# A change to a kernel

A Trainium2 kernel in raw Bass. Each change is traced through the code before it is run; then its result is given, and at the end why.

## The inputs

From the reference program:

~~~python
D_MODEL = 1024
BATCH = 1
SEQ = 1024
DEPTH = 2
CHUNK = 64
N_META = 16
DA_HEADS = 4
DA_HEAD_DIM = 64
DA_QK_W = DA_HEADS * 2 * DA_HEAD_DIM
DA_V_W = DA_HEADS * 2 * DA_HEAD_DIM
SW_HEADS = 8
SW_KV_HEADS = 2
SW_GROUP = SW_HEADS // SW_KV_HEADS
SW_HEAD_DIM = 64
SW_Q_W = SW_HEADS * SW_HEAD_DIM
SW_KV_W = SW_KV_HEADS * SW_HEAD_DIM
WINDOW = 128
WIN_CHUNKS = WINDOW // CHUNK
N_BUCKETS = 32
MAX_DISTANCE = 128
N_BIAS_HEADS = DA_HEADS + SW_HEADS
D_FF = ((8 * D_MODEL // 3 + 255) // 256) * 256
OFF_AK = DA_QK_W
OFF_AV = 2 * DA_QK_W
OFF_BQ = OFF_AV + DA_V_W
OFF_BK = OFF_BQ + SW_Q_W
OFF_BV = OFF_BK + SW_KV_W
OFF_GA = OFF_BV + SW_KV_W
OFF_GB = OFF_GA + D_MODEL
D_IN = OFF_GB + D_MODEL
ALPHA = (2 * DEPTH) ** 0.25
BETA = (8 * DEPTH) ** -0.25
LN_EPS = 1e-5
RMS_EPS = 1e-5
Q_BLOCK = 128
NEG_INF = -1e30
kernel_name = 'hybrid_diffattn_swa_sinks_streaming_encoder'
_drawn_inputs = setup_inputs
def setup_inputs(seed: int = 0) -> dict:
    key = jax.random.key(seed)
    ks = jax.random.split(key, 24)
    def nrm(k, shape, scale):
        return jax.random.normal(k, shape, jnp.float32) * scale
    return {
        'x': nrm(ks[0], (BATCH, SEQ, D_MODEL), 1.0),
        'meta_tokens': nrm(ks[1], (N_META, D_MODEL), 1.0),
        'ln_in_g': 1.0 + nrm(ks[2], (D_MODEL,), 0.05),
        'ln_in_b': nrm(ks[3], (D_MODEL,), 0.05),
        'rel_bias': nrm(ks[4], (N_BUCKETS, N_BIAS_HEADS), 0.5),
        'w_in': nrm(ks[5], (DEPTH, D_MODEL, D_IN), D_MODEL ** -0.5),
        'lambda_q1': nrm(ks[6], (DEPTH, DA_HEAD_DIM), 0.1),
        'lambda_k1': nrm(ks[7], (DEPTH, DA_HEAD_DIM), 0.1),
        'lambda_q2': nrm(ks[8], (DEPTH, DA_HEAD_DIM), 0.1),
        'lambda_k2': nrm(ks[9], (DEPTH, DA_HEAD_DIM), 0.1),
        'subln_g': 1.0 + nrm(ks[10], (DEPTH, 2 * DA_HEAD_DIM), 0.05),
        'sinks': nrm(ks[11], (DEPTH, SW_HEADS), 0.5),
        'w_proj_a': nrm(ks[12], (DEPTH, DA_V_W, D_MODEL), BETA * DA_V_W ** -0.5),
        'w_proj_b': nrm(ks[13], (DEPTH, SW_Q_W, D_MODEL), BETA * SW_Q_W ** -0.5),
        'w_out': nrm(ks[14], (DEPTH, D_MODEL, D_MODEL), BETA * D_MODEL ** -0.5),
        'ln1_g': 1.0 + nrm(ks[15], (DEPTH, D_MODEL), 0.05),
        'ln1_b': nrm(ks[16], (DEPTH, D_MODEL), 0.05),
        'w_ffn_in': nrm(ks[17], (DEPTH, D_MODEL, 2 * D_FF), D_MODEL ** -0.5),
        'w_ffn_out': nrm(ks[18], (DEPTH, D_FF, D_MODEL), BETA * D_FF ** -0.5),
        'ln2_g': 1.0 + nrm(ks[19], (DEPTH, D_MODEL), 0.05),
        'ln2_b': nrm(ks[20], (DEPTH, D_MODEL), 0.05),
    }
def setup_inputs(seed=0):
    import zlib
    import numpy as np
    out = dict(_drawn_inputs(seed))
    spreads = {}
    factors = {'meta_tokens': 2.742,
     'lambda_q1': 64.0,
     'lambda_k1': 8.0,
     'lambda_q2': 8.0,
     'lambda_k2': 8.0,
     'subln_g': 8.0,
     'sinks': 35.375}
    for name, (base, spread) in spreads.items():
        noise = np.random.default_rng([zlib.crc32(name.encode()), seed]).standard_normal(out[name].shape)
        drawn = base * np.exp(spread * noise) if base else spread * noise
        out[name] = __import__('jax').numpy.asarray(drawn.astype(out[name].dtype))
    for name, factor in factors.items():
        out[name] = (out[name] * factor).astype(out[name].dtype)
    return out
~~~

## The kernel

This version passes the check below. Parts that the changes do not touch are left out, as marked.

~~~python
import math
import numpy as np
import concourse.bass as bass
from concourse import mybir
F32 = mybir.dt.float32
F32R = mybir.dt.float32r
ALU = mybir.AluOpType
ACT = mybir.ActivationFunctionType
P = 128
DEPTH = 2
D = 1024
KT = D // P
META = 16
SEQ = 1024
TOK = META + SEQ
CHUNK = 64
DA_HEADS, SW_HEADS, SW_KV = 4, 8, 2
HD = 64
D_FF = 2816
FT = D_FF // P
FGROUPS = (8, 8, 6)
ALPHA = (2 * DEPTH) ** 0.25
LN_EPS = 1e-5
RMS_EPS = 1e-5
NEG = -1e30
N_BUCKETS, MAX_DISTANCE = 32, 128
N_BIAS = DA_HEADS + SW_HEADS
CH = [(0, 348), (348, 346), (694, 346)]
NCH = len(CH)
CW = 348
V_SLABS = 7
DA_SLABS = 8
SW_SLABS = 3
M_SLABS = 3 * KT
O_SLABS = KT
S_DA = V_SLABS
S_SW = S_DA + DA_SLABS
S_M = S_SW + SW_SLABS
S_O = S_M + M_SLABS
S_F = S_O + O_SLABS
SLABS = S_F + sum(2 * n + KT for n in FGROUPS)
TILES = 1 + SEQ // P
Q0 = [0] + [META + P * t for t in range(TILES - 1)]
NQ = [META] + [P] * (TILES - 1)
HEADS = DA_HEADS + SW_HEADS // SW_KV
BOFF = TOK - 1
BW = TOK + P
WOFF, WW = 2 * P + META, 3 * P + META
DCOL = TOK - P
SWD, SWF, SWD1, SWN, SWW = 64, 192, 208, 336, 352
SWP = 64
PC_LAM, PC_SUB, PC_SINK, PC_G1, PC_B1, PC_G2, PC_B2 = 0, 1, 2, 10, 18, 26, 34
NPAR = 42
class Lin:
    def __init__(self, c=0, t=()):
        self.c, self.t = c, tuple(t)
    def __add__(self, n):
        return Lin(self.c + n, self.t)
    def __mul__(self, n):
        return Lin(self.c * n, [(r, k * n) for r, k in self.t])
    def value(self):
        e = self.c
        for r, k in self.t:
            e = r * k + e
        return e
def at_least(n):
    return n.value() if isinstance(n, Lin) else n
def past(n):
    return at_least(n + 1)
class Groups:
    def __init__(self, n, beside):
        self.bank = [4 if i in beside else i % 6 for i in range(n)]
        self.total = [self.bank.count(b) for b in range(6)]
    def before(self, b, g):
        return self.bank[:g].count(b)
    def uses(self, L, b, g, per=0, reg=None):
        t = [(L, self.total[b])]
        if reg is not None:
            t.append((reg, self.before(b, g + per) - self.before(b, g)))
        return Lin(self.before(b, g), t)
    def at(self, L, g, per=0, reg=None):
        b = self.bank[g]
        assert reg is None or b == self.bank[g + per]
        count = Lin(g, [(L, len(self.bank))] + ([(reg, per)] if reg is not None else []))
        return count, b, self.uses(L, b, g, per, reg)
G_DA, G_M = 3 * S_DA, 3 * S_M
G_O = G_M + 12 * KT
G_F = G_O + 3 * O_SLABS
GR = Groups(3 * SLABS + 3 * KT, range(G_DA, G_M))
def is_da(hh):
    return hh < DA_HEADS
def p_cols(hh, i):
    if is_da(hh):
        return 0, Q0[i] + NQ[i]
    return (SWP + SWD, SWP + SWD + META) if i == 0 else (SWP + (SWD if i == 1 else 0), SWP + SWD1)
def blocks(hh, i):
    if is_da(hh):
        return [(META + P * j, P, 1 + j, 0) for j in range(i)] + [(0, META, 0, 0)]
    if i == 0:
        return [(SWP + SWD, META, 0, m) for m in range(2)]
    before = [(0, P, i - 1, m) for m in range(2) if i >= 2]
    return before + [(SWP + SWD, P, i, m) for m in range(2)] + [(SWP + SWF, META, 0, m) for m in range(2)]
def batches(hh, i):
    return -(-len(blocks(hh, i)) // 4)
def runs(bl, b0):
    out = []
    for j in range(b0, min(b0 + 4, len(bl))):
        if out and out[-1][2] == bl[j][1]:
            out[-1][1] = j + 1
        else:
            out.append([j, j + 1, bl[j][1]])
    return out
TRB = [0]
# ... lines 114 to 116 left out
def term(reg, per):
    return [(reg, per)] if reg is not None else []
def slabn(L, s, per=0, reg=None):
    return Lin(s, [(L, SLABS)] + term(reg, per))
def tile(L, hh, i, reg=None):
    return Lin(TILES * hh + i, [(L, HEADS * TILES)] + term(reg, 2 * TILES))
def da_tile(L, hh, i, reg=None):
    return Lin(TILES * hh + i, [(L, DA_HEADS * TILES)] + term(reg, 2 * TILES))
def sw_tile(L, hh, i):
    return Lin(TILES * (hh - DA_HEADS) + i, [(L, (HEADS - DA_HEADS) * TILES)])
def transposed(L, hh, i, reg=None):
    return Lin(TRB[TILES * hh + i] + TILES * hh + i,
               [(L, TRB[-1] + HEADS * TILES)] + term(reg, TRB[2 * TILES] + 2 * TILES))
def p_transposed(L, st, n, reg):
    return transposed(L, *st[n], reg) + (-1 if n else 0)
def o_transposed(L, st, n, reg):
    if n + 1 < len(st):
        return p_transposed(L, st, n + 1, reg) + batches(*st[n + 1])
    return transposed(L, *st[n], reg) + batches(*st[n])
def apar(hh, i):
    return (TILES * hh + i) % 2
def ppar(hh, i):
    return (TILES * hh + i) % 3
def steps(hhs):
    return [(hh, i) for hh in hhs for i in range(TILES)]
def fill(hh, i):
    if is_da(hh):
        return [divmod(i, NCH)] if i < 6 else []
    return [(0, (i - 1) // 2)] if hh < HEADS - 1 and i in (1, 3, 5) else []
def fill_slab(hh):
    return S_DA + 2 * hh if is_da(hh) else S_SW + hh - DA_HEADS
def fill_group(L, hh, so, c, reg):
    return GR.at(L, 3 * (fill_slab(hh) + so) + c, 12 if reg is not None else 0, reg)
def ln_steps():
    return [(c if c < NCH else None, c - 1 if c else None) for c in range(NCH + 1)]
def bucket_onehot():
    half, exact = N_BUCKETS // 2, N_BUCKETS // 4
    d = np.arange(BW) - BOFF
    n = np.abs(d)
    large = exact + (np.log(np.maximum(n, 1).astype(np.float32) / np.float32(exact))
                     / np.float32(math.log(MAX_DISTANCE / exact)) * np.float32(half - exact)).astype(np.int32)
    b = np.where(d > 0, half, 0) + np.where(n < exact, n, np.minimum(large, half - 1))
    return (np.arange(N_BUCKETS)[:, None] == b[None, :]).astype(np.float32)
def build(nc, xT, wst, par, lnin, lamv, table, onehot, eye, outT):
    def sem(name):
        return nc.alloc_semaphore(name)
    top = [2176]
    def place(name, shape, dt=F32, at=None):
        o = top[0] if at is None else at
        end = o + -(-4 * int(np.prod(shape[1:])) // 32) * 32
        if at is None:
            top[0] = end
        return nc.alloc_sbuf_tensor_at(name, shape, dt, offset=o), end
    xhi, _ = place("xhi", [P, KT, TOK], F32R)
    xlo, g0 = place("xlo", [P, KT, TOK], F32R)
    ghi, _ = place("ghi", [P, KT, TOK], F32R)
    glo, g1 = place("glo", [P, KT, TOK], F32R)
# ... lines 174 to 190 left out
    T, _ = place("T", [P, 2, TOK])
# ... lines 192 to 207 left out
    SQ, STD, RSTD, HALF = 0, 4 * CW, 5 * CW, 3 * CW
    scb = [nc.alloc_psum_tensor(f"scores{m}", [P, 2 * 512], F32) for m in range(2)]
    bank = [scb[b // 2][:, 512 * (b % 2):512 * (b % 2) + 512] for b in range(4)]
    bank += [nc.alloc_psum_tensor(f"bank{i}", [P, 512], F32)[:, :] for i in range(4, 8)]
    TB, OB = bank[6], bank[7]
    turning = [bank[6], bank[5]]
    brows = nc.dram_tensor("brows", [N_BIAS, BW], F32, kind="Internal").ap()
    drep = nc.dram_tensor("drep", [DA_HEADS, P, BW], F32, kind="Internal").ap()
    wrep = nc.dram_tensor("wrep", [SW_HEADS, P, WW], F32, kind="Internal").ap()
    raw_landed = [sem("raw_landed0"), sem("raw_landed1")]
    whi_ready, wlo_ready, group_ready = sem("whi_ready"), sem("wlo_ready"), sem("group_ready")
    bank_free = [sem(f"bank_free{i}") for i in range(6)]
    vtr_ready, vtr_used = sem("vtr_ready"), sem("vtr_used")
    bias_landed = [sem("bias_landed0"), sem("bias_landed1")]
    sbias_landed = [sem("sbias_landed0"), sem("sbias_landed1")]
    scores_ready, scores_used, part_max, nmx_ready = (
        sem("scores_ready"), sem("scores_used"), sem("part_max"), sem("nmx_ready"))
    exp_ready, sink_exp, den_ready, recip_ready, coef_ready, a_ready = (
        sem("exp_ready"), sem("sink_exp"), sem("den_ready"), sem("recip_ready"), sem("coef_ready"),
        sem("a_ready"))
    tr_ready, tr_evac, av_ready, sq_o, ms_ready, rms_ready, o_ready = (
        sem("tr_ready"), sem("tr_evac"), sem("av_ready"), sem("sq_o"), sem("ms_ready"), sem("rms_ready"),
        sem("o_ready"))
    at_clear, pad_ready, cur_ready = sem("at_clear"), sem("pad_ready"), sem("cur_ready")
    ghi_ready, g_ready, gmid_ready, merged = sem("ghi_ready"), sem("g_ready"), sem("gmid_ready"), sem("merged")
    hhi_ready, h_ready, y_ready = sem("hhi_ready"), sem("h_ready"), sem("y_ready")
    acc_done, mean_ready, xc_ready, sq_ready, sq_summed, std_ready, rstd_ready = (
        sem("acc_done"), sem("mean_ready"), sem("xc_ready"), sem("sq_ready"), sem("sq_summed"), sem("std_ready"),
        sem("rstd_ready"))
    xn_ready, xf_ready, xhi_ready, x_ready = sem("xn_ready"), sem("xf_ready"), sem("xhi_ready"), sem("x_ready")
    in_landed = [sem(f"in_landed{c}") for c in range(NCH)]
    par_landed, brow_landed, rep_landed, out_landed = (
        sem("par_landed"), sem("brow_landed"), sem("rep_landed"), sem("out_landed"))
    cst_ready, lam_sum, lam_exp, lam_ready, brow_psum, brow_ready, mask_ready = (
        sem("cst_ready"), sem("lam_sum"), sem("lam_exp"), sem("lam_ready"), sem("brow_psum"), sem("brow_ready"),
        sem("mask_ready"))
    pe_waits, dve_waits, pool_waits = sem("pe_waits"), sem("dve_waits"), sem("pool_waits")
    BACC = 1 + NCH * KT
    MACC = 1 + NCH * (KT - 1)
    block = nc.Block()
    block.__enter__()
    @block.sync
    def _(sp):
        for dst, src in ((ident, eye), (parb, par), (lng, lnin), (tab, table), (oh, onehot)):
            sp.dma_start(dst[:], src).then_inc(par_landed, 16)
        sp.dma_start(lamb[:], lamv.partition_broadcast(P)).then_inc(par_landed, 16)
        for c, (c0, cw) in enumerate(CH):
            sp.dma_start(y[:, :, c0:c0 + cw], xT[:, :, c0:c0 + cw]).then_inc(in_landed[c], 16)
        sp.dma_start(wraw[:, 0], wst[0]).then_inc(raw_landed[0], 16)
        sp.dma_start(wraw[:, 1], wst[1]).then_inc(raw_landed[1], 16)
        sp.wait_ge(brow_ready, 1)
        sp.dma_start(brows, brow[:]).then_inc(brow_landed, 16)
        sp.wait_ge(brow_landed, 16)
        for h in range(DA_HEADS):
            sp.dma_start(drep[h], brows[h].partition_broadcast(P)).then_inc(rep_landed, 16)
        for h in range(SW_HEADS):
            sp.dma_start(wrep[h], brows[DA_HEADS + h, BOFF - WOFF:BOFF - WOFF + WW].partition_broadcast(P)) \
                .then_inc(rep_landed, 16)
# ... lines 266 to 269 left out
                    .then_inc(raw_landed[j], 16)
        sp.wait_ge(wlo_ready, at_least(DEPTH * SLABS - 1))
        sp.dma_start(wraw[:, 0], wst[DEPTH * SLABS]).then_inc(raw_landed[0], 16)
        sp.wait_ge(xf_ready, 24 * (2 * DEPTH + 1))
        sp.dma_start(outT, y[:, :, META:TOK]).then_inc(out_landed, 16)
        sp.wait_ge(out_landed, 16)
    @block.tensor
    def _(pe):
        X, G = (xhi, xlo), (ghi, glo)
        for primed in (group_ready, scores_ready, tr_ready):
            pe.sem_inc(primed, 1)
        def group(src, k0, nk, slot, c, g, tiles=None):
            _, b, uses = g
            c0, cw = CH[c]
            pe.wait_ge(bank_free[b], past(uses))
            hi, lo = src
            for k in range(k0, k0 + nk):
                if tiles is not None:
                    pe.wait_ge(tiles[0], at_least(tiles[1] + (k + 1)))
                    pe.sem_inc(pe_waits, 1)
                for n, (w, x) in enumerate(((whi, hi), (whi, lo), (wlo, hi))):
                    mm = pe.matmul(bank[b][:, 0:cw], w[:, slot, k], x[:, k, c0:c0 + cw],
                                   start=(k == k0 and n == 0), stop=(k == k0 + nk - 1 and n == 2))
            mm.then_inc(group_ready, 1)
        def layer_norm(n):
            def mean(c):
                c0, cw = CH[c]
                if c:
                    pe.wait_ge(xc_ready, at_least(n * 24 + 8 * c))
                if not n.t:
                    pe.wait_ge(in_landed[c], 16)
                    for k in range(KT):
                        mm = pe.matmul(OB[:, 0:cw], ones[:, :], y[:, k, c0:c0 + cw], start=(k == 0),
                                       stop=(k == KT - 1))
                    mm.then_inc(mean_ready, 1)
                    return
                pe.wait_ge(acc_done, at_least(n * BACC + (MACC + c + 1 - BACC)))
                pe.matmul(OB[:, 0:cw], ones[:, :], acc[:, c0:c0 + cw], start=True, stop=True) \
                    .then_inc(mean_ready, 1)
            mean(0)
            for c, (_, cw) in enumerate(CH):
                for k in range(KT):
                    e = 8 * c + k
                    if k == KT - 1 and c + 1 < NCH:
                        mean(c + 1)
                    pe.wait_ge(sq_ready, at_least(n * 24 + (e + 1)))
                    if k == 0 and c:
                        pe.wait_ge(std_ready, at_least(n * 3 + c))
                    pe.matmul(TB[:, 0:cw], ones[:, :], scr[:, SQ + (e % 4) * CW:SQ + (e % 4) * CW + cw],
                              start=(k == 0), stop=(k == KT - 1)).then_inc(sq_summed, 1)
        def scores(L, hh, i, reg):
# ... lines 321 to 323 left out
            for m in range(2):
                rows = slice(HD * m, HD * m + HD)
                q = Q[rows, qp, q0:q0 + nq]
                if t.c or m:
                    pe.wait_ge(scores_used, past(t * 2 + (m - 1)))
                    if i == 0:
                        pe.sem_inc(pe_waits, 1)
                if is_da(hh):
                    for k0 in range(0, q0 + nq, 512):
# ... lines 333 to 350 left out
        def out_transpose(L, st, n, reg):
            hh, i = st[n]
            nq, use = NQ[i], o_transposed(L, st, n, reg)
            pe.wait_ge(tr_evac, past(use + (-1)))
            pe.wait_ge(o_ready, past(tile(L, hh, i, reg) + 1))
            if i == 0:
                pe.sem_inc(pe_waits, 1)
            pe.transpose(turning[use.c % 2][:, 0:nq], osb[0:nq, :], ident[0:nq, 0:nq]).then_inc(tr_ready, 1)
        def transposes(L, st, n, reg):
# ... lines 360 to 363 left out
            else:
                pe.wait_ge(exp_ready, at_least(t * 2 + 2))
            if not is_da(hh) and i >= 2:
                pe.wait_ge(pad_ready, at_least(Lin(1, [(L, 1)])))
            for b0 in range(0, len(bl), 4):
                use = p_transposed(L, st, n, reg) + b0 // 4
                pe.wait_ge(tr_evac, past(use + (-1 if n or b0 else 0)))
                if i == 0:
                    pe.sem_inc(pe_waits, 1)
                for j, (col, nk, _, m) in enumerate(bl[b0:b0 + 4]):
                    mm = pe.transpose(turning[use.c % 2][0:nk, P * j:P * j + nq],
                                      pr[ppar(hh, i)][0:nq, m, col:col + nk], ident[0:nq, 0:nq])
                mm.then_inc(tr_ready, 1)
        def values(L, st, n, reg):
# ... lines 378 to 380 left out
            pe.wait_ge(o_ready, past(t))
            pe.sem_inc(pe_waits, 1)
            if is_da(hh):
                if i == 0:
                    pe.wait_ge(at_clear, at_least(Lin(1, [(L, 1)])))
                    pe.sem_inc(pe_waits, 1)
                for j, (_, nk, vt, _) in enumerate(bl):
                    v = V[0:nk, vt, bass.ds(reg * (2 * P) + P * hh, P)]
# ... lines 389 to 398 left out
        def attention(L, hhs, reg):
            st = steps(hhs)
            for n in range(-2, len(st) + 1):
                if 0 <= n < len(st):
                    transposes(L, st, n, reg)
                if n + 2 < len(st):
                    hh, i = st[n + 2]
                    if i == 0:
                        pe.wait_ge(bank_free[4], past(GR.uses(L, 4, 3 * fill_slab(hh), 12 if reg is not None else 0, reg)))
                        pe.sem_inc(pe_waits, 1)
                    scores(L, hh, i, reg)
                if 0 <= n < len(st):
# ... lines 411 to 414 left out
                            pe.wait_ge(wlo_ready, at_least(slabn(L, s, 4, reg) + 1))
                        group(X, 0, KT, s % 2, c, fill_group(L, hh, so, c, reg))
                if n >= 1:
                    out_transpose(L, st, n - 1, reg)
                if 0 <= n < len(st):
                    values(L, st, n, reg)
        pe.wait_ge(par_landed, 96)
        for j, (c0, cw) in enumerate(((0, 512), (512, 512), (1024, BW - 1024))):
            mm = pe.matmul(bank[j][0:N_BIAS, 0:cw], tab[:, :], oh[:, c0:c0 + cw], start=True, stop=True)
        mm.then_inc(brow_psum, 1)
        pe.wait_ge(brow_ready, 1)
        pe.wait_ge(cst_ready, 3)
        layer_norm(Lin(0))
        with pe.Fori(0, DEPTH) as L:
            for s in range(V_SLABS):
                pe.wait_ge(wlo_ready, at_least(slabn(L, s) + 1))
                for c in range(NCH):
                    group(X, 0, KT, s % 2, c, GR.at(L, 3 * s + c),
                          (x_ready, Lin(8 * c, [(L, 48)])) if s == 0 else None)
                if 1 <= s <= 5:
                    v = s - 1
                    for c in range(NCH):
                        _, b, uses = GR.at(L, 3 * v + c)
                        pe.wait_ge(bank_free[b], past(uses + 1))
                    for b in range(3):
                        if b != 1:
                            pe.wait_ge(vtr_used, past(Lin(3 * v + max(b - 1, 0), [(L, 15)])))
                        for j in range(4 * b, min(4 * b + 4, TILES)):
                            mm = pe.transpose(bank[6 + b % 2][0:NQ[j], P * (j - 4 * b):P * (j - 4 * b) + P],
                                              pr[0][:, 0, Q0[j]:Q0[j] + NQ[j]], ident[:, :])
                        mm.then_inc(vtr_ready, 1)
            for b in (0, 1, 2, 3, 5):
                pe.wait_ge(bank_free[b], past(GR.uses(L, b, G_DA)))
            pe.wait_ge(vtr_used, past(Lin(15, [(L, 15)])))
            pe.sem_inc(pe_waits, 1)
            with pe.Fori(0, DA_HEADS // 2) as h:
                attention(L, (0, 1), h)
            attention(L, range(DA_HEADS, HEADS), None)
            pe.wait_ge(scores_used, past(Lin(2 * HEADS * TILES, [(L, 2 * HEADS * TILES)])))
            pe.sem_inc(pe_waits, 1)
            pe.wait_ge(tr_evac, past(transposed(L, HEADS, 0)))
            pe.sem_inc(pe_waits, 1)
            with pe.Fori(0, KT // 2) as m:
                for r in range(2):
                    for gate in range(2):
                        s = S_M + 3 * r + gate
                        pe.wait_ge(wlo_ready, at_least(slabn(L, s, 6, m) + 1))
                        for c in range(NCH):
                            group(X, 0, KT, s % 2, c, GR.at(L, G_M + 12 * r + 3 * gate + c, 24, m))
                    s = S_M + 3 * r + 2
                    pe.wait_ge(wlo_ready, at_least(slabn(L, s, 6, m) + 1))
                    for c in range(NCH):
                        if r == 0:
                            pe.wait_ge(g_ready, at_least(Lin(8 * c + 8, [(L, 40)])))
                        for ab in range(2):
                            group(G, 4 * ab, 4, s % 2, c, GR.at(L, G_M + 12 * r + 6 + 2 * c + ab, 24, m))
            with pe.Fori(0, O_SLABS // 2) as m:
                for r in range(2):
                    pe.wait_ge(wlo_ready, at_least(slabn(L, S_O + r, 2, m) + 1))
                    for c in range(NCH):
                        split = (gmid_ready, Lin(0, [(L, 8)])) if c == 1 else (g_ready, Lin(24 + 4 * c, [(L, 40)]))
                        group(G, 0, KT, (S_O + r) % 2, c, GR.at(L, G_O + 3 * r + c, 6, m), split if r == 0 else None)
            layer_norm(Lin(1, [(L, 2)]))
            s, g, hs = S_F, G_F, 0
            for n in FGROUPS:
                with pe.Fori(0, n) as t:
                    for r in range(2):
                        pe.wait_ge(wlo_ready, at_least(slabn(L, s + r, 2, t) + 1))
                        for c in range(NCH):
                            group(X, 0, KT, (s + r) % 2, c, GR.at(L, g + 3 * r + c, 6, t),
                                  (x_ready, Lin(24 + 8 * c, [(L, 48)])) if hs == 0 and r == 0 else None)
                s, g, hs = s + 2 * n, g + 6 * n, hs + n
                pe.wait_ge(h_ready, past(Lin(3 * hs, [(L, 3 * FT)])))
                pe.sem_inc(pe_waits, 1)
                with pe.Fori(0, KT // 2) as m:
                    for r in range(2):
                        pe.wait_ge(wlo_ready, at_least(slabn(L, s + r, 2, m) + 1))
                        for c in range(NCH):
                            group(G, 0, n, (s + r) % 2, c, GR.at(L, g + 3 * r + c, 6, m))
                s, g = s + KT, g + 3 * KT
            layer_norm(Lin(2, [(L, 2)]))
    @block.scalar
    def _(act):
        def split_hi(sn, slot, rawn):
            act.wait_ge(raw_landed[slot], at_least(rawn))
            act.activation(whi[:, slot], wraw[:, slot], ACT.Copy).then_inc(whi_ready, 1)
        def next_hi(L, s, g, per=0, reg=None):
            act.wait_ge(group_ready, past(g[0]))
            split_hi(slabn(L, s + 1, per, reg), (s + 1) % 2,
                     Lin(16 * ((s + 1) // 2 + 1), [(L, 8 * SLABS)] + term(reg, 8 * per)))
        def evac(g, dst, c, func=ACT.Copy, scale=1.0):
            count, b, _ = g
            act.wait_ge(group_ready, past(count + 1))
            act.activation(dst, bank[b][:, 0:CH[c][1]], func, scale=scale).then_inc(bank_free[b], 1)
        def layer_norm(n, gb, k0):
            for c, d in ln_steps():
                if c is not None:
                    c0, cw = CH[c]
                    for k in range(KT):
                        e = 8 * c + k
                        act.wait_ge(xc_ready, at_least(n * 24 + (e + 1)))
                        if e >= 4:
                            act.wait_ge(sq_summed, at_least(n * 24 + (e - 3)))
                        act.activation(scr[:, SQ + (e % 4) * CW:SQ + (e % 4) * CW + cw], y[:, k, c0:c0 + cw],
                                       ACT.Square).then_inc(sq_ready, 1)
                    act.wait_ge(sq_summed, at_least(n * 24 + 8 * (c + 1)))
                    if c:
                        act.wait_ge(rstd_ready, at_least(n * 3 + c))
                    act.activation(scr[:, STD:STD + cw], TB[:, 0:cw], ACT.Sqrt, bias=cst[:, 1:2]) \
                        .then_inc(std_ready, 1)
                if d is not None:
                    c0, cw = CH[d]
                    for k in range(KT):
                        act.wait_ge(xf_ready, at_least(n * 24 + (8 * d + k + 1)))
                        act.activation(xhi[:, k, c0:c0 + cw], y[:, k, c0:c0 + cw], ACT.Copy).then_inc(xhi_ready, 1)
        def load_bias(buf, h):
            for p0, c0, c1 in ((0, 0, TOK - CHUNK), (CHUNK, TOK - CHUNK, TOK)):
                src = bass.AP(tensor=drep.tensor, offset=h * (P * BW) + (p0 * (BW - 1) + BOFF - DCOL + c0),
                              ap=[[BW - 1, P - p0], [1, c1 - c0]])
                act.dma_start(T[p0:P, buf, c0:c1], src).then_inc(bias_landed[buf], 16)
        def load_window_bias(j, pieces=range(7)):
            parts = ((0, CHUNK, 0, CHUNK, -CHUNK),
                     (0, P, SWD, CHUNK, 0), (CHUNK, P, SWD + CHUNK, CHUNK, CHUNK),
                     (0, P, SWF, META, -(META + P)),
                     (0, P, SWD1, CHUNK, 0), (CHUNK, P, SWD1 + CHUNK, CHUNK, CHUNK),
                     (0, P, SWN, META, -META))
            for piece in pieces:
                p0, p1, c0, w, d0 = parts[piece]
                src = bass.AP(tensor=wrep.tensor, offset=P * WW * j + p0 * (WW - 1) + WOFF + d0,
                              ap=[[WW - 1, p1 - p0], [4 * P * WW, 2], [1, w]])
                act.dma_start(swb[p0:p1, j % 2, :, c0:c0 + w], src).then_inc(sbias_landed[j % 2], 16)
        def exps(L, hh, i, reg):
            t, par, nq = tile(L, hh, i, reg), ppar(hh, i), NQ[i]
            c0, c1 = p_cols(hh, i)
            for m in range(2):
                act.wait_ge(nmx_ready, at_least(t * 2 + (m + 1)))
                nmx = stat[0:nq, par, 2 + m:3 + m]
                act.activation(pr[par][0:nq, m, c0:c1], pr[par][0:nq, m, c0:c1], ACT.Exp, bias=nmx,
                               accum_out=stat[0:nq, par, 4 + m:5 + m]).then_inc(exp_ready, 1)
            if not is_da(hh):
                act.activation(stat[0:nq, par, 6:8], stat[0:nq, par, 6:8], ACT.Exp).then_inc(sink_exp, 1)
# ... lines 556 to 620 left out
        with act.Fori(0, DEPTH) as L:
            act.wait_ge(scores_used, past(Lin(0, [(L, 2 * HEADS * TILES)])))
            load_window_bias(0)
            for s in range(V_SLABS):
                next_hi(L, s, GR.at(L, 3 * s))
                for c in range(NCH):
                    c0, cw = CH[c]
                    g = GR.at(L, 3 * s + c)
                    if s < 5:
                        if c == 0 and s:
                            act.wait_ge(vtr_ready, at_least(Lin(3 * s, [(L, 15)])))
                        evac(g, pr[0][:, 0, c0:c0 + cw], c)
# ... lines 633 to 638 left out
            with act.Fori(0, KT // 2) as m:
                for r in range(2):
                    for gate in range(2):
                        s, g = S_M + 3 * r + gate, G_M + 12 * r + 3 * gate
                        next_hi(L, s, GR.at(L, g, 24, m), 6, m)
                        act.wait_ge(merged, past(Lin(3 * r, [(L, 24), (m, 6)])))
                        for c, (c0, cw) in enumerate(CH):
                            evac(GR.at(L, g + c, 24, m), scr[:, HALF * gate + c0:HALF * gate + c0 + cw], c, ACT.Sigmoid)
                    next_hi(L, S_M + 3 * r + 2, GR.at(L, G_M + 12 * r + 6, 24, m), 6, m)
# ... lines 648 to 650 left out
            layer_norm(Lin(1, [(L, 2)]), cur, PC_G1)
            s, g, hs = S_F, G_F, 0
            for n in FGROUPS:
                with act.Fori(0, n) as t:
                    next_hi(L, s, GR.at(L, g, 6, t), 2, t)
                    act.wait_ge(hhi_ready, past(Lin(3 * hs, [(L, 3 * FT), (t, 3)])))
                    for c, (c0, cw) in enumerate(CH):
                        evac(GR.at(L, g + c, 6, t), scr[:, c0:c0 + cw], c, ACT.Silu)
                    next_hi(L, s + 1, GR.at(L, g + 3, 6, t), 2, t)
                s, g, hs = s + 2 * n, g + 6 * n, hs + n
                with act.Fori(0, KT // 2) as m:
                    for r in range(2):
# ... lines 663 to 666 left out
    def _(dve):
        def layer_norm(n, gb, k0):
            for c, d in ln_steps():
                if c is not None:
                    c0, cw = CH[c]
                    dve.wait_ge(mean_ready, at_least(n * 3 + (c + 1)))
                    for k in range(KT):
                        dve.tensor_tensor(y[:, k, c0:c0 + cw], y[:, k, c0:c0 + cw], OB[:, 0:cw], ALU.subtract) \
                            .then_inc(xc_ready, 1)
                if d is not None:
                    c0, cw = CH[d]
                    dve.wait_ge(std_ready, at_least(n * 3 + (d + 1)))
                    rstd = scr[:, RSTD:RSTD + cw]
                    dve.reciprocal(rstd, scr[:, STD:STD + cw]).then_inc(rstd_ready, 1)
                    dve.wait_ge(rstd_ready, at_least(n * 3 + (d + 1)))
                    dve.wait_ge(sq_ready, at_least(n * 24 + (8 * d + 8)))
                    for j in range(KT + 2):
                        if j < KT:
                            dve.scalar_tensor_tensor(out=y[:, j, c0:c0 + cw], in0=y[:, j, c0:c0 + cw],
                                                     scalar=gb[:, k0 + j:k0 + j + 1], in1=rstd, op0=ALU.mult,
                                                     op1=ALU.mult).then_inc(xn_ready, 1)
                        k = j - 2
                        if k >= 0:
                            dve.wait_ge(xn_ready, at_least(n * 24 + (8 * d + k + 1)))
                            dve.tensor_scalar(y[:, k, c0:c0 + cw], y[:, k, c0:c0 + cw],
                                              gb[:, k0 + KT + k:k0 + KT + k + 1], None, ALU.add).then_inc(xf_ready, 1)
        def output(L, st, n, reg):
            hh, i = st[n]
            t, par, nq = tile(L, hh, i, reg), ppar(hh, i), NQ[i]
            dve.wait_ge(tr_ready, past(o_transposed(L, st, n - 1, reg) + 1 if n else transposed(L, hh, i, reg)))
            if is_da(hh):
                dve.wait_ge(rms_ready, at_least(da_tile(L, hh, i, reg) + 1))
                dve.tensor_scalar(osb[0:nq, :], OB[0:nq, 0:P], stat[0:nq, par, 8:9], stat[0:nq, par, 12:13],
                                  ALU.mult, ALU.mult).then_inc(o_ready, 1)
            else:
                dve.wait_ge(av_ready, at_least(t + 1))
                for m in range(2):
                    cols = slice(HD * m, HD * m + HD)
                    ins = dve.tensor_scalar(osb[0:nq, cols], OB[0:nq, cols], stat[0:nq, par, 8 + m:9 + m], None,
                                            ALU.mult)
                ins.then_inc(o_ready, 1)
        def combine(L, hh, i, reg):
            t, par, nq = tile(L, hh, i, reg), ppar(hh, i), NQ[i]
            c0, c1 = p_cols(hh, i)
            st = lambda a, b: stat[0:nq, par, a:b]
# ... lines 712 to 727 left out
        def score_tile(L, st, n, reg):
            hh, i = st[n]
            t, par, nq, q0 = tile(L, hh, i, reg), ppar(hh, i), NQ[i], Q0[i]
            dve.wait_ge(tr_ready, past(p_transposed(L, st, n - 3, reg) + batches(*st[n - 3]) if n >= 3
                                       else transposed(L, *st[0], reg)))
            if i == 0 and is_da(hh):
                dve.wait_ge(bias_landed[hh], at_least(Lin(32, [(L, 64), (reg, 32)])))
            elif i == 0:
                dve.wait_ge(sbias_landed[hh % 2], at_least(Lin(112 * ((hh - DA_HEADS) // 2 + 1), [(L, 224)])))
            for m in range(2):
                dve.wait_ge(scores_ready, past(t * 2 + (m + 1)))
                dve.sem_inc(dve_waits, 1)
                if is_da(hh):
                    w, b0 = q0 + nq, DCOL - q0
# ... lines 742 to 748 left out
                    if not last:
                        ins.then_inc(part_max, 1)
                        if m == 0:
                            dve.wait_ge(scores_ready, past(t * 2 + 2))
                            dve.sem_inc(dve_waits, 1)
                        dve.wait_ge(part_max, at_least(Lin(2 * hh + m + 1, [(L, 2 * DA_HEADS), (reg, 4)])))
                        dve.sem_inc(dve_waits, 1)
                        ins = dve.tensor_tensor_reduce(pr[par][0:nq, m, first:w],
                                                       bank[4][0:nq, META * m:META * m + w - first],
# ... lines 758 to 775 left out
        def attention(L, hhs, reg):
            st = steps(hhs)
            for n in range(-2, len(st) + 1):
                if 0 <= n + 1 < len(st) and is_da(st[n + 1][0]):
                    combine(L, *st[n + 1], reg)
                if n >= 1:
                    output(L, st, n - 1, reg)
                if 0 <= n < len(st) and not is_da(st[n][0]):
                    combine(L, *st[n], reg)
                if n + 2 < len(st):
                    score_tile(L, st, n + 2, reg)
# ... lines 787 to 808 left out
        for j, (c0, cw) in enumerate(((0, 512), (512, 512), (1024, BW - 1024))):
# ... lines 810 to 812 left out
        with dve.Fori(0, DEPTH) as L:
# ... lines 814 to 824 left out
            dve.wait_ge(cur_ready, at_least(Lin(1, [(L, 1)])))
            dve.sem_inc(dve_waits, 1)
            with dve.Fori(0, DA_HEADS // 2) as h:
                attention(L, (0, 1), h)
            attention(L, range(DA_HEADS, HEADS), None)
            dve.wait_ge(tr_evac, past(transposed(L, HEADS, 0)))
            for c, (c0, cw) in enumerate(CH):
# ... lines 832 to 834 left out
                for k in range(KT):
                    dve.tensor_tensor(glo[:, k, c0:c0 + cw], y[:, k, c0:c0 + cw], ghi[:, k, c0:c0 + cw].bitcast(F32),
                                      ALU.subtract).then_inc(g_ready, 1)
            with dve.Fori(0, KT // 2) as m:
                for r in range(2):
                    for c, (c0, cw) in enumerate(CH):
                        for ab in range(2):
                            _, gb, gu = GR.at(L, G_M + 12 * r + 3 * ab + c, 24, m)
                            dve.wait_ge(bank_free[gb], past(gu + 1))
                            count, b, _ = GR.at(L, G_M + 12 * r + 6 + 2 * c + ab, 24, m)
                            dve.wait_ge(group_ready, past(count + 1))
                            gate = scr[:, HALF * ab + c0:HALF * ab + c0 + cw]
                            dve.tensor_tensor(gate, gate, bank[b][:, 0:cw], ALU.mult).then_inc(bank_free[b], 1)
            dve.wait_ge(group_ready, past(GR.at(L, G_O)[0]))
            for c, (c0, cw) in enumerate(CH):
# ... lines 850 to 852 left out
                if c == 1:
                    dve.wait_ge(ghi_ready, at_least(Lin(24 + 16, [(L, 48)])))
                    for k in range(KT):
                        dve.tensor_tensor(glo[:, k, c0:c0 + cw], y[:, k, c0:c0 + cw],
                                          ghi[:, k, c0:c0 + cw].bitcast(F32), ALU.subtract).then_inc(gmid_ready, 1)
            dve.wait_ge(g_ready, at_least(Lin(40, [(L, 40)])))
            dve.sem_inc(dve_waits, 1)
            dve.wait_ge(gmid_ready, at_least(Lin(8, [(L, 8)])))
            dve.sem_inc(dve_waits, 1)
            with dve.Fori(0, O_SLABS // 2) as m:
                for r in range(2):
                    for c, (c0, cw) in enumerate(CH):
                        count, b, uses = GR.at(L, G_O + 3 * r + c, 6, m)
                        yk, hk, lk = (z[:, bass.ds(m * 2 + r, 1), c0:c0 + cw].rearrange("p a q -> p (a q)")
                                      for z in (y, xhi, xlo))
                        dve.wait_ge(group_ready, past(count + 1))
                        dve.scalar_tensor_tensor(out=yk, in0=hk.bitcast(F32), scalar=ALPHA, in1=bank[b][:, 0:cw],
                                                 op0=ALU.mult, op1=ALU.add).then_inc(bank_free[b], 1)
# ... lines 871 to 873 left out
            layer_norm(Lin(1, [(L, 2)]), cur, PC_G1)
            s, g, hs = S_F, G_F, 0
            for n in FGROUPS:
                with dve.Fori(0, n) as t:
                    dve.wait_ge(h_ready, past(Lin(3 * hs, [(L, 3 * FT), (t, 3)])))
                    for c, (c0, cw) in enumerate(CH):
                        _, gb, gu = GR.at(L, g + c, 6, t)
                        dve.wait_ge(bank_free[gb], past(gu + 1))
                        count, b, uses = GR.at(L, g + 3 + c, 6, t)
                        hf = scr[:, HALF + c0:HALF + c0 + cw]
                        dve.wait_ge(group_ready, past(count + 1))
                        dve.tensor_tensor(hf, scr[:, c0:c0 + cw], bank[b][:, 0:cw], ALU.mult).then_inc(bank_free[b], 1)
                        dve.wait_ge(bank_free[b], past(uses + 1))
                        dve.tensor_copy(ghi[:, bass.ds(t, 1), c0:c0 + cw].rearrange("p a q -> p (a q)"), hf) \
                            .then_inc(hhi_ready, 1)
                s, g, hs = s + 2 * n, g + 6 * n, hs + n
                with dve.Fori(0, KT // 2) as m:
                    for r in range(2):
                        for c, (c0, cw) in enumerate(CH):
                            count, b, _ = GR.at(L, g + 3 * r + c, 6, m)
                            yk = y[:, bass.ds(m * 2 + r, 1), c0:c0 + cw].rearrange("p a q -> p (a q)")
                            dve.wait_ge(group_ready, past(count + 1))
                            dve.scalar_tensor_tensor(out=yk, in0=yk, scalar=ALPHA if hs == n else 1.0,
                                                     in1=bank[b][:, 0:cw], op0=ALU.mult,
                                                     op1=ALU.add).then_inc(bank_free[b], 1)
# ... lines 899 to 901 left out
    def _(pool):
        def split_lo(sn, slot):
            pool.wait_ge(whi_ready, at_least(sn + 1))
            pool.tensor_tensor(wlo[:, slot], wraw[:, slot], whi[:, slot].bitcast(F32), ALU.subtract) \
                .then_inc(wlo_ready, 1)
        def next_lo(L, s, per=0, reg=None):
            split_lo(slabn(L, s + 1, per, reg), (s + 1) % 2)
        def clear_acc(n):
            pool.wait_ge(mean_ready, at_least(n * 3))
            pool.sem_inc(pool_waits, 1)
            pool.memset(acc[:, :], 0.0).then_inc(acc_done, 1)
        def add_y(n, src, e, c, per=0, reg=None):
            c0, cw = CH[c]
            prev = n * BACC + (1 + e - BACC)
            pool.wait_ge(acc_done, at_least(Lin(prev.c, prev.t + tuple(term(reg, per)))))
            pool.tensor_tensor(acc[:, c0:c0 + cw], acc[:, c0:c0 + cw], src, ALU.add).then_inc(acc_done, 1)
        def layer_norm(n):
            for d, (c0, cw) in enumerate(CH):
                for k in range(KT):
                    pool.wait_ge(xhi_ready, at_least(n * 24 + (8 * d + k + 1)))
                    pool.tensor_tensor(xlo[:, k, c0:c0 + cw], y[:, k, c0:c0 + cw],
                                       xhi[:, k, c0:c0 + cw].bitcast(F32), ALU.subtract).then_inc(x_ready, 1)
        def attention(L, hhs, reg):
            st = steps(hhs)
            for n in range(-2, len(st) + 1):
                if n >= 1 and is_da(st[n - 1][0]):
                    hh, i = st[n - 1]
                    par, nq, d = ppar(hh, i), NQ[i], da_tile(L, hh, i, reg)
                    pool.wait_ge(sq_o, at_least(d + 1))
                    pool.sem_inc(pool_waits, 1)
                    pool.tensor_scalar(stat[0:nq, par, 11:12], stat[0:nq, par, 10:11], 1.0 / P, RMS_EPS, ALU.mult,
                                       ALU.add).then_inc(ms_ready, 1)
                    pool.wait_ge(ms_ready, at_least(d + 1))
                    pool.tensor_tensor(stat[0:nq, par, 12:13], stat[0:nq, par, 11:12], cst[0:nq, 0:1], ALU.pow) \
                        .then_inc(rms_ready, 1)
                if 0 <= n < len(st):
                    hh, i = st[n]
                    for so, c in fill(hh, i):
                        if c == 0:
                            next_lo(L, fill_slab(hh) + so, 4, reg)
        for primed in (merged, h_ready):
            pool.sem_inc(primed, 1)
        pool.memset(T[:, :, TOK - CHUNK:TOK], NEG).then_inc(mask_ready, 1)
        pool.memset(swb[:, :, :, :], NEG).then_inc(mask_ready, 1)
        pool.wait_ge(cst_ready, 3)
        split_lo(Lin(0), 0)
        layer_norm(Lin(0))
        pool.wait_ge(lam_ready, 3 * DEPTH)
        with pool.Fori(0, DEPTH) as L:
            pool.tensor_copy(cur[:, :], parb[:, bass.ds(L, 1), :].rearrange("p a n -> p (a n)")).then_inc(cur_ready, 1)
            for s in range(V_SLABS):
                next_lo(L, s)
                if s == 0:
                    pool.memset(aT[0:META, :, 0, :], 0.0).then_inc(at_clear, 1)
            with pool.Fori(0, DA_HEADS // 2) as h:
                attention(L, (0, 1), h)
            pool.wait_ge(tr_ready, past(transposed(L, DA_HEADS, 0)))
            pool.sem_inc(pool_waits, 1)
            for p in pr:
                ins = pool.memset(p[:, :, 0:SWP], 0.0)
            ins.then_inc(pad_ready, 1)
            attention(L, range(DA_HEADS, HEADS), None)
            with pool.Fori(0, KT // 2) as m:
                for r in range(2):
                    for j in range(3):
                        next_lo(L, S_M + 3 * r + j, 6, m)
                    for c, (c0, cw) in enumerate(CH):
                        for ab in range(2):
                            _, b, uses = GR.at(L, G_M + 12 * r + 6 + 2 * c + ab, 24, m)
                            pool.wait_ge(bank_free[b], past(uses + 1))
                        yk = y[:, bass.ds(m * 2 + r, 1), c0:c0 + cw].rearrange("p a q -> p (a q)")
                        pool.tensor_tensor(yk, scr[:, c0:c0 + cw], scr[:, HALF + c0:HALF + c0 + cw],
                                           ALU.add).then_inc(merged, 1)
            for c, (c0, cw) in enumerate(CH):
                for k in range(KT if c != 1 else 0):
                    pool.wait_ge(ghi_ready, at_least(Lin(24 + 8 * c + k + 1, [(L, 48)])))
                    pool.tensor_tensor(glo[:, k, c0:c0 + cw], y[:, k, c0:c0 + cw], ghi[:, k, c0:c0 + cw].bitcast(F32),
                                       ALU.subtract).then_inc(g_ready, 1)
            clear_acc(Lin(1, [(L, 2)]))
            with pool.Fori(0, O_SLABS // 2) as m:
                for r in range(2):
                    next_lo(L, S_O + r, 2, m)
                    for c, (c0, cw) in enumerate(CH):
                        pool.wait_ge(y_ready, at_least(Lin(3 * r + c + 1, [(L, 24), (m, 6)])))
                        yk = y[:, bass.ds(m * 2 + r, 1), c0:c0 + cw].rearrange("p a q -> p (a q)")
                        add_y(Lin(1, [(L, 2)]), yk, 3 * r + c, c, 6, m)
            layer_norm(Lin(1, [(L, 2)]))
            clear_acc(Lin(2, [(L, 2)]))
            s, g, hs = S_F, G_F, 0
            for n in FGROUPS:
                with pool.Fori(0, n) as t:
                    next_lo(L, s, 2, t)
                    next_lo(L, s + 1, 2, t)
                    for c, (c0, cw) in enumerate(CH):
                        pool.wait_ge(hhi_ready, past(Lin(3 * hs + c + 1, [(L, 3 * FT), (t, 3)])))
                        gh, gl = (z[:, bass.ds(t, 1), c0:c0 + cw].rearrange("p a q -> p (a q)") for z in (ghi, glo))
                        pool.tensor_tensor(gl, scr[:, HALF + c0:HALF + c0 + cw], gh.bitcast(F32), ALU.subtract) \
                            .then_inc(h_ready, 1)
                s, g, hs = s + 2 * n, g + 6 * n, hs + n
                with pool.Fori(0, KT // 2) as m:
                    for r in range(2):
                        next_lo(L, s + r, 2, m)
                        if hs == FT:
                            for c, (c0, cw) in enumerate(CH):
                                _, b, uses = GR.at(L, g + 3 * r + c, 6, m)
                                pool.wait_ge(bank_free[b], past(uses + 1))
# ... lines 1008 to 1012 left out
def _tiles(w):
    k, m = w.shape
    return w.reshape(k // P, P, m // P, P).transpose(2, 1, 0, 3)
def weight_stream(w_in, w_pa, w_pb, w_out, w_f1, w_f2):
    out = []
    perm = [HD * h + i for j in range(4) for h in (j, j + 4) for i in range(HD)]
    for l in range(DEPTH):
        w = w_in[l]
        aq, ak, av, bq, bk, bv, ga, gb = np.split(w, [512, 1024, 1536, 2048, 2176, 2304, 3328], axis=1)
        aq, ak, av, bq, bk, bv, ga, gb = (_tiles(z) for z in (aq, ak, av, bq[:, perm], bk, bv, ga, gb))
        slabs = [*av, bv[0], aq[0], ak[0]]
# ... lines 1024 to 1045 left out
def kernel(x, meta_tokens, ln_in_g, ln_in_b, rel_bias, w_in, lambda_q1, lambda_k1, lambda_q2, lambda_k2,
# ... lines 1047 to 1069 left out
    aps = {k: nc.dram_tensor(k, v.shape, mybir.dt.from_np(v.dtype), kind="ExternalInput").ap()
           for k, v in arrays.items()}
    outT = nc.dram_tensor("outT", (P, KT, SEQ), F32, kind="ExternalOutput").ap()
# ... lines 1073 to 1077 left out
~~~

## The check

Each version is built for the chip and then run in the instruction-level simulator with its race detector on. The run must end, and the outputs must be finite and agree with the reference within bounds. A version can fail by a data race, a semaphore race, a deadlock, NaN or inf, wrong values, a read of memory that it has not written, or a refusal by the build. The simulator fills memory that was never written with NaN and refuses most reads of bytes that still belong to an earlier tile.

## Change 1, to the kernel above

~~~diff
--- before.py
+++ after.py
@@ -234,7 +234,8 @@
     acc_done, mean_ready, xc_ready, sq_ready, sq_summed, std_ready, rstd_ready = (
         sem("acc_done"), sem("mean_ready"), sem("xc_ready"), sem("sq_ready"), sem("sq_summed"), sem("std_ready"),
         sem("rstd_ready"))
-    xn_ready, xf_ready, xhi_ready, x_ready = sem("xn_ready"), sem("xf_ready"), sem("xhi_ready"), sem("x_ready")
+    xn_ready, xf_ready, xhi_ready = sem("xn_ready"), sem("xf_ready"), sem("xhi_ready")
+    x_ready, xtail_ready = sem("x_ready"), sem("xtail_ready")
     in_landed = [sem(f"in_landed{c}") for c in range(NCH)]
     par_landed, brow_landed, rep_landed, out_landed = (
         sem("par_landed"), sem("brow_landed"), sem("rep_landed"), sem("out_landed"))
@@ -244,6 +245,7 @@
     pe_waits, dve_waits, pool_waits = sem("pe_waits"), sem("dve_waits"), sem("pool_waits")
     BACC = 1 + NCH * KT
     MACC = 1 + NCH * (KT - 1)
+    TAIL = KT // 2
     block = nc.Block()
     block.__enter__()
     @block.sync
@@ -285,12 +287,17 @@
             hi, lo = src
             for k in range(k0, k0 + nk):
                 if tiles is not None:
-                    pe.wait_ge(tiles[0], at_least(tiles[1] + (k + 1)))
+                    ready, count = tiles[k]
+                    pe.wait_ge(ready, at_least(count))
                     pe.sem_inc(pe_waits, 1)
                 for n, (w, x) in enumerate(((whi, hi), (whi, lo), (wlo, hi))):
                     mm = pe.matmul(bank[b][:, 0:cw], w[:, slot, k], x[:, k, c0:c0 + cw],
                                    start=(k == k0 and n == 0), stop=(k == k0 + nk - 1 and n == 2))
             mm.then_inc(group_ready, 1)
+        def norm_tiles(n, c):
+            pool_tiles = KT if c < NCH - 1 else KT - TAIL
+            return [(x_ready, n * (3 * KT - TAIL) + (8 * c + k + 1)) if k < pool_tiles
+                    else (xtail_ready, n * TAIL + (k - pool_tiles + 1)) for k in range(KT)]
         def layer_norm(n):
             def mean(c):
                 c0, cw = CH[c]
@@ -430,7 +437,7 @@
                 pe.wait_ge(wlo_ready, at_least(slabn(L, s) + 1))
                 for c in range(NCH):
                     group(X, 0, KT, s % 2, c, GR.at(L, 3 * s + c),
-                          (x_ready, Lin(8 * c, [(L, 48)])) if s == 0 else None)
+                          norm_tiles(Lin(0, [(L, 2)]), c) if s == 0 else None)
                 if 1 <= s <= 5:
                     v = s - 1
                     for c in range(NCH):
@@ -472,7 +479,8 @@
                 for r in range(2):
                     pe.wait_ge(wlo_ready, at_least(slabn(L, S_O + r, 2, m) + 1))
                     for c in range(NCH):
-                        split = (gmid_ready, Lin(0, [(L, 8)])) if c == 1 else (g_ready, Lin(24 + 4 * c, [(L, 40)]))
+                        split = [(gmid_ready, Lin(k + 1, [(L, 8)])) if c == 1
+                                 else (g_ready, Lin(24 + 4 * c + k + 1, [(L, 40)])) for k in range(KT)]
                         group(G, 0, KT, (S_O + r) % 2, c, GR.at(L, G_O + 3 * r + c, 6, m), split if r == 0 else None)
             layer_norm(Lin(1, [(L, 2)]))
             s, g, hs = S_F, G_F, 0
@@ -482,7 +490,7 @@
                         pe.wait_ge(wlo_ready, at_least(slabn(L, s + r, 2, t) + 1))
                         for c in range(NCH):
                             group(X, 0, KT, (s + r) % 2, c, GR.at(L, g + 3 * r + c, 6, t),
-                                  (x_ready, Lin(24 + 8 * c, [(L, 48)])) if hs == 0 and r == 0 else None)
+                                  norm_tiles(Lin(1, [(L, 2)]), c) if hs == 0 and r == 0 else None)
                 s, g, hs = s + 2 * n, g + 6 * n, hs + n
                 pe.wait_ge(h_ready, past(Lin(3 * hs, [(L, 3 * FT)])))
                 pe.sem_inc(pe_waits, 1)
@@ -690,6 +698,11 @@
                             dve.wait_ge(xn_ready, at_least(n * 24 + (8 * d + k + 1)))
                             dve.tensor_scalar(y[:, k, c0:c0 + cw], y[:, k, c0:c0 + cw],
                                               gb[:, k0 + KT + k:k0 + KT + k + 1], None, ALU.add).then_inc(xf_ready, 1)
+            c0, cw = CH[-1]
+            for k in range(KT - TAIL, KT):
+                dve.wait_ge(xhi_ready, at_least(n * 24 + (16 + k + 1)))
+                dve.tensor_tensor(xlo[:, k, c0:c0 + cw], y[:, k, c0:c0 + cw], xhi[:, k, c0:c0 + cw].bitcast(F32),
+                                  ALU.subtract).then_inc(xtail_ready, 1)
         def output(L, st, n, reg):
             hh, i = st[n]
             t, par, nq = tile(L, hh, i, reg), ppar(hh, i), NQ[i]
@@ -917,7 +930,7 @@
             pool.tensor_tensor(acc[:, c0:c0 + cw], acc[:, c0:c0 + cw], src, ALU.add).then_inc(acc_done, 1)
         def layer_norm(n):
             for d, (c0, cw) in enumerate(CH):
-                for k in range(KT):
+                for k in range(KT if d < NCH - 1 else KT - TAIL):
                     pool.wait_ge(xhi_ready, at_least(n * 24 + (8 * d + k + 1)))
                     pool.tensor_tensor(xlo[:, k, c0:c0 + cw], y[:, k, c0:c0 + cw],
                                        xhi[:, k, c0:c0 + cw].bitcast(F32), ALU.subtract).then_inc(x_ready, 1)
~~~

### Trace

1. The hunks, in the diff's order.
- Semaphores: `xtail_ready` is allocated beside `x_ready`.
- Constant: `TAIL = KT // 2`, which is 4.
- PE `group`: `tiles` becomes a list of (semaphore, count), indexed by k. New `norm_tiles(n, c)`.
- PE slab 0 of each layer: uses `norm_tiles(Lin(0, [(L, 2)]), c)`.
- PE O slabs: `split` is rewritten as a list over `gmid_ready` / `g_ready`.
- PE first FFN slab: uses `norm_tiles(Lin(1, [(L, 2)]), c)`.
- DVE `layer_norm`: four new subtracts write `xlo[:, 4..7, 694:1040]`, reading `y` and `xhi` and incrementing `xtail_ready`.
- Pool `layer_norm`: in the last chunk, k runs over 0..3 instead of 0..7.

2. Do the new counts add up? Pool increments `x_ready` 8 + 8 + 4 = 20 times per norm, and `3 * KT - TAIL` is 20. For norm 0, c=0 waits 1..8, c=1 waits 9..16, and c=2 waits 17..20 for k 0..3, then `xtail_ready` 1..4 for k 4..7. For n=1 (L=0, middle) the bases are 20 and 4. For n=2 (start of L=1), `Lin(0, [(L, 2)])` gives bases 40 and 8. For n=3 they are 60 and 12. Norm 4 has no PE waiter. `Lin` supports `* int` and `+ int`, and each semaphore has one incrementing engine. The counts agree.

3. The O split: before, c=0 waited 24 + k + 1, c=2 waited 32 + k + 1 on `g_ready`, and c=1 waited k + 1 on `gmid_ready`. The list gives `24 + 4 * c + k + 1` and `k + 1` with the same L terms, 40 and 8. `group` is called there with k0=0, nk=KT, so indices 0..7 exist. Nothing alters.

4. Are the new DVE operands legal and ready? All start at partition 0 in SBUF, so the quadrant hazard in the Trainium skill's VectorE page does not arise. DVE already writes the F32R tensor `glo` by the same kind of subtract. `y` tile k was written by DVE itself; the wait `xhi_ready >= n*24 + 17 + k` is met by ACT's copy, which itself waited `xf_ready` for that tile. That is a semaphore path back to DVE, which matters because the skill says DVE's pipeline drain does not make a same-engine read-after-write safe. Here it is safe.

5. Can the DVE tail wait hang? ACT's last chunk, d=2, needs `xf_ready` n*24 + 17..24, and DVE issues all of these before its first tail wait. ACT's copies wait on nothing from the tail. PE's c=2 group waits `xtail_ready`, behind no DVE instruction that needs that group. No cycle.

6. Could the tail overwrite `xlo` while PE still reads it? PE issues `mean(c)` after the earlier groups, and the skill says matmuls complete in program order. DVE waited `mean_ready` n*3 + 3 before the last chunk. The old readers are finished. New readers on PE: slab 0 of a layer and the first FFN slab wait `xtail_ready`, and the slabs after each follow it on PE.

7. Later overwrites of the tail's inputs. In the FFN, `y` is written by DVE behind `group_ready`, whose c=2 group waited the tail. The M-stage write of `y` by Pool waits `bank_free`, counted after such groups. The next `xhi` write by ACT waits `xf_ready` from a later norm. All are ordered.

8. What did Pool's removed waits cover? Pool used to wait `xhi_ready` up to n*24 + 24 before leaving a norm; it now stops at n*24 + 20 (d=2, k=3). Which Pool instructions come next, per norm?
- After norm 0: `pool.wait_ge(lam_ready, 3 * DEPTH)`, then the copy into `cur`. Which parameter tile norm 0 uses is left out, but the `lnin` load into `lng` suggests `lng`.
- After the middle norm: `clear_acc`, which waits `mean_ready` n*3 with n=2, i.e. 6, all of norms 0 and 1. `acc` was read by those means. Closed.
- After the closing norm at L=0: the loop returns to `pool.tensor_copy(cur[:, :], parb[:, bass.ds(L, 1), :]...)` with L=1. No printed wait stands before it.

9. Is `cur` still being read then? DVE's norm reads `gb[:, k0 + j:k0 + j + 1]` as gain and `gb[:, k0 + KT + k:...]` as bias. The middle call is printed as `layer_norm(Lin(1, [(L, 2)]), cur, PC_G1)`. The closing DVE call is within omitted lines 899-901, but `PC_G2, PC_B2 = 26, 34` are columns of the same 42-wide parameter row, which `cur` holds for the layer.

10. Closing norm of L=0, n=2, last chunk, by hand. DVE issues: j=0 gain 0, j=1 gain 1, j=2 gain 2 and bias 0, ..., j=5 gain 5 and bias 3, j=6 gain 6 and bias 4, j=7 gain 7 and bias 5, j=8 bias 6, j=9 bias 7. Bias 3 raises `xf_ready` to 48 + 20; ACT copies that tile and raises `xhi_ready` to 68. Pool's last wait in the norm is exactly 68. Pool subtracts tile 3 and goes on to overwrite all 42 columns of `cur`. Gains 6 and 7 and biases 4..7 come after bias 3 on DVE, and no semaphore from them reaches Pool.

11. Does another wait order it? With the old loop, Pool waited for 72, which needs ACT's copy of tile 7 and so `xf_ready` 72, the last bias read. That was the only printed order between DVE's last reads of `cur` and the copy. `cur_ready` is incremented by the copy and guards only the readers of the new value. Pool's next waits, in `next_lo`, follow the copy. The back edge of a per-engine `Fori` prints no barrier; the Trainium skill states that engines run in parallel and synchronise only through semaphores.

12. Is an overlap also likely in time? Pool has one subtract of 346 columns left after `xhi_ready` 68, while DVE has several operations of that size left. With or without overlap the accesses are unordered. Wrong norm parameters for tiles 4..7 would be a later symptom.

13. Weighing: counts, operands, the hang question and `xlo` itself close. The lost order is the Pool copy into `cur` at L=1 against DVE's reads of columns 32, 33 and 38..41 in the closing norm of L=0. It depends on the omitted DVE call using `cur`, which the column layout supports. The forecast is a data race on `cur`, reported by the detector before any output is compared.

Verdict before the run: it fails with a data race (chance of passing: 12 in 100).

### Result

The version failed with a data race.

~~~text
RaceCondition: Single-core race (core 0)
WRITE(cur_77) without proper synchronization with prior op READ(cur_77) which is DVE instruction #1420, but this WRITE is only synchronized with DVE instructions through #1419.
Prior Instruction I-12738 : DVE TensorScalarPtr out=[dt.float32@y_65_set+6934:[[8320, 128], [1, 346]]] in=[dt.float32@y_65_set+6934:[[8320, 128], [1, 346]], dt.float32@cur_77_set+32:[[42, 128], [1, 1]], dt.float32@scr_72_set+1740:[[2088, 128], [1, 346]]] op0=AluOpType.mult reverse0=False op1=AluOpType.mult reverse1=False apply_transpose=False is_tensor_scalar_addr=False is_scalar_tensor_tensor=True is_tensor_tensor_scan=False negate_second_output=False  update:S[xn_ready]++1
Current Instruction I-12819 :  PL TensorCopy out=[dt.float32@cur_77_set:[[42, 128], [1, 42]]] in=[dt.float32@parb_76_set:R[Pool_tmp_12824][[84, 128], [1, 42]]]  update:S[cur_ready]++1
~~~

## Trying a fix

Steps 10 and 11 found this fault: the message's `cur_77_set+32` is gain 6, the DVE read #1420 right after bias 3 (#1419). The Pool copy needs the norm's end; `xtail_ready` at 4 + 8L, waited at the copy, supplies it and keeps the split.

~~~diff
--- before.py
+++ after.py
@@ -962,4 +962,5 @@
         pool.wait_ge(lam_ready, 3 * DEPTH)
         with pool.Fori(0, DEPTH) as L:
+            pool.wait_ge(xtail_ready, at_least(Lin(TAIL, [(L, 2 * TAIL)])))
             pool.tensor_copy(cur[:, :], parb[:, bass.ds(L, 1), :].rearrange("p a n -> p (a n)")).then_inc(cur_ready, 1)
             for s in range(V_SLABS):
~~~

At L=1 the wait is for 12, the last tail subtract of norm 2, which DVE issues after every read of `cur` and after `xhi_ready` 72, so the old order returns in full. At L=0 it is 4, met by norm 0. Those tails wait only on ACT's copies, so no cycle arises; later increments come from DVE in order. The middle norm still lacks the old wait, but `clear_acc` covers it. A race hidden in left-out lines remains a small risk. Chance of passing: 88 in 100.

The patched version passed the check.

The run confirms that the added wait orders the copy behind norm 2's reads of `cur`; the patched version was not run on a chip. It cures the fault and keeps the split, giving up any overlap of the copy with DVE's tail. "but `clear_acc` covers it" is too wide: at L=0 the middle norm dropped the waits for `xhi_ready` 45 to 48, and `mean_ready` 6 orders `acc`, not those. By the printed code, a wait before the copy for `xf_ready` at 24 + 48L, which is 72 at L=1, would also do; it was not run.

## Why change 1 failed

The rule is the one in the message and in the Trainium skill's overview: engines synchronise only through semaphores, and unsynced access to the same memory is a real hazard. Before the change, Pool's wait for tile 7's subtract also protected `cur`, although that subtract does not touch `cur`. A chip could therefore use layer 1 parameters in layer 0; not run.

The trace in hindsight. The forecast was right, and steps 8 to 11 decided it. The patched version passed with an order added at the copy alone, which bears them out.

Step 8 is false in a side remark, "`acc` was read by those means": under `if not n.t`, norm 0's means read `y`; only norm 1's three of those six read `acc`. The closure stands.

Step 9 rested on a left-out DVE call and inferred `cur` from the column layout; the message settles that doubt. The timing in step 12 was not tested.

To carry over. When a loop that waits on another engine is shortened, list every later access on the waiting engine to memory that other engines also use, overwrites above all, and check which of them were ordered only by the dropped waits, including the first instruction of the next outer iteration.
